# Forward pass of three transformer blocks with mixed attention, 256 tokens

A Trainium2 kernel in Tile, and a series of changes to it. Each change is traced through the code, then its result is given.

The kernel runs 256 tokens, as two groups of 128 partitions, through three blocks: forgetting attention with retention, compressed sparse attention with pooling, and gated linear attention, each followed by an MLP. Weights arrive by DMA from the sync queue and `unit` splits those of the large projections and the MLPs into a high and a low F32R part; `mm3` and `proj_ws` form a product from three matmuls that accumulate in PSUM. The eight PSUM banks are shared by the tags "A" (4), "L" (2) and "T" (2), and SBUF is divided among the pools `one`, `wp` and `sp`, whose tags hold fixed numbers of slots. The Vector, Scalar and GpSimd engines do normalisation, softmax, gating and the splits. Generated semaphores order conflicting accesses (two Tensor engine instructions get queue order only), and a tile's slot is reused only after every access to the earlier tile has finished.

## The inputs

The reference program's inputs, by name, type and shape:

~~~text
x: float32 [1, 256, 1024]
c: float32 [1, 1024]
w_ada: float32 [1, 1024, 6144]
b_ada: float32 [1, 6144]
w_in: float32 [1, 1024, 4104]
b_forget: float32 [1, 8]
q_norm_gain: float32 [1, 64]
k_norm_gain: float32 [1, 64]
fox_out_gain: float32 [1, 8, 64]
ret_out_gain: float32 [1, 4, 128]
w_out: float32 [1, 1024, 1024]
w_mlp_in: float32 [1, 1024, 4096]
w_mlp_out: float32 [1, 4096, 1024]
a_w_in_2: float32 [1, 1024, 1816]
a_cmp_pos_2: float32 [1, 2, 32, 64]
a_cmp_w1_2: float32 [1, 2, 2048, 64]
a_cmp_b1_2: float32 [1, 2, 64]
a_cmp_w2_2: float32 [1, 2, 64, 64]
a_pool_w_2: float32 [1, 4, 128, 128]
a_pool_scale_2: float32 [1, 512]
a_w_out_2: float32 [1, 1024, 1024]
c_w_in_2: float32 [1, 1024, 3088]
c_gate_w2_2: float32 [1, 16, 512]
c_gate_b_2: float32 [1, 512]
c_norm_g_2: float32 [1, 256]
c_w_out_2: float32 [1, 1024, 1024]
ln1_g_2: float32 [2, 1024]
ln1_b_2: float32 [2, 1024]
ln2_g_2: float32 [2, 1024]
ln2_b_2: float32 [2, 1024]
mlp_w1_2: float32 [2, 1024, 4096]
mlp_w2_2: float32 [2, 4096, 1024]
~~~

## The kernel

This version passes the check below.

~~~python
import math
from contextlib import ExitStack
import numpy as np
import concourse.bass as bass
import concourse.tile as tile
from concourse import mybir
from concourse._compat import with_exitstack
F32 = mybir.dt.float32
F32R = mybir.dt.float32r
BF16 = mybir.dt.bfloat16
U8 = mybir.dt.uint8
AF = mybir.ActivationFunctionType
ALU = mybir.AluOpType
AX = mybir.AxisListType
PSUM = bass.MemoryType.PSUM
P = 128
D = 1024
KT = 8
ALPHA = 4 ** 0.25
EPS = 1e-6
LN_EPS = 1e-5
NEG = -1e30
UNIT = 1088
C_ID, C_TRI, C_ONE, C_BTRI, C_SUF, C_MASK, C_GLA = (128 * i for i in range(7))
C_CMPA = 896
C_CMPM = C_CMPA + 32
C_END = C_CMPM + 32
V_C = 0
V_BADA = V_C + 8
V_GMIX = V_BADA + 48
V_GQ = V_GMIX + 8
V_GK = V_GQ + 1
V_BF = V_GK + 1
V_LN = V_BF + 8
V_PSC = V_LN + 64
V_NG = V_PSC + 4
V_POS = V_NG + 8
V_B1 = V_POS + 32
V_END = V_B1 + 2
@with_exitstack
def net(ctx: ExitStack, tc: tile.TileContext, a: dict, out: bass.AP):
    nc = tc.nc
    nc.scalar.preload_act_table_set("natural_log_exp_and_others")
    one = ctx.enter_context(tc.tile_pool(name="one", bufs=1))
    wp = ctx.enter_context(tc.tile_pool(name="wp", bufs=1))
    sp = ctx.enter_context(tc.tile_pool(name="sp", bufs=1))
    ps = ctx.enter_context(tc.tile_pool(name="ps", bufs=1, space=PSUM))
    uid = [0]
    def nm(s):
        uid[0] += 1
        return f"{s}_{uid[0]}"
    def b4(dt=F32, s="b4"):
        return sp.tile([P, 1056], dt, tag="b4", bufs=10, name=nm(s))[:, :1024]
    def b2(dt=F32, s="b2"):
        return sp.tile([P, 512], dt, tag="b2", bufs=14, name=nm(s))
    def aug():
        return sp.tile([P, 1056], F32, tag="b4", bufs=10, name=nm("aug")).rearrange("p (j h n) -> p j h n", j=2, h=8)
    def sm(n, s="sm", dt=F32, p=P):
        return sp.tile([P, n], dt, tag="sm%d" % (32 if n <= 32 else 128), bufs=24 if n <= 32 else 5, name=nm(s))[:p]
    def xt(s="x"):
        return sp.tile([P, 1024], F32, tag="x", bufs=2, name=nm(s))
    def actT(s):
        return sp.tile([P, KT, 256], F32R, tag="actT", bufs=4, name=nm(s))
    def bankA(s="pa"):
        return ps.tile([P, 512], F32, tag="A", bufs=4, name=nm(s))
    def bankL(s="pl"):
        return ps.tile([P, 512], F32, tag="L", bufs=2, name=nm(s))
    def bankT(s="pt"):
        return ps.tile([P, 512], F32, tag="T", bufs=2, name=nm(s))
    V, S, G, T = nc.vector, nc.scalar, nc.gpsimd, nc.tensor
    def tt(o, x, y, op, e=None):
        (e or V).tensor_tensor(o, x, y, op=op)
    def mm(o, l, r, start, stop):
        T.matmul(o, l, r, start=start, stop=stop)
    def mm3(o, lhs, rhs, start, stop):
        (lh, ll), (rh, rl) = lhs, rhs
        mm(o, lh, rl, start, False)
        mm(o, ll, rh, False, False)
        mm(o, lh, rh, False, stop)
    cst = one.tile([P, C_END], F32, name="cst")
    vec = one.tile([P, V_END], F32, name="vec")
    xs = [xt("x0"), xt("x1")]
    nc.sync.dma_start(vec, a["vec"])
    for t in range(2):
        nc.sync.dma_start(xs[t], a["x"][t * P:(t + 1) * P, :])
    nc.sync.dma_start(cst, a["cst"])
    ident = cst[:, C_ID:C_ID + P]
    tri = cst[:, C_TRI:C_TRI + P]
    ones = cst[:, C_ONE:C_ONE + P]
    identb = one.tile([P, P], BF16, name="identb")
    maskb = one.tile([P, P], BF16, name="maskb")
    glam = one.tile([P, P], U8, name="glam")
    G.tensor_copy(identb, ident)
    G.tensor_copy(maskb, cst[:, C_MASK:C_MASK + P])
    G.tensor_copy(glam, cst[:, C_GLA:C_GLA + P])
    def load(src, n, ada=False):
        raw = wp.tile([P, 1024 if ada else UNIT], F32, tag="rada" if ada else "raw", bufs=2 if ada else 3, name=nm("raw"))
        nc.sync.dma_start(raw[:, :n], src)
        return raw[:, :n]
    def unit(src, n, e=None, wide=False):
        if wide:
            raw = b4(s="wraw")[:, :n]
            nc.sync.dma_start(raw, src)
        else:
            raw = load(src, n)
        hi = wp.tile([P, UNIT], F32R, tag="wh", bufs=7, name=nm("wh"))[:, :n]
        lo = wp.tile([P, UNIT], F32R, tag="wl", bufs=7, name=nm("wl"))[:, :n]
        S.copy(hi, raw)
        tt(lo, raw, hi.bitcast(F32), ALU.subtract, e)
        return hi, lo
    def rstd(v, n):
        y = sm(n, "rs")
        w = sm(n, "rw")
        S.activation(w, v, AF.Ln)
        S.activation(y, w, AF.Exp, scale=-0.5)
        if n == 1:
            V.tensor_scalar(w, y, y, v, op0=ALU.mult, op1=ALU.mult)
        else:
            tt(w, y, y, ALU.mult)
            tt(w, w, v, ALU.mult)
        V.tensor_scalar(w, w, -0.5, 1.5, op0=ALU.mult, op1=ALU.add)
        r = sm(n, "rr")
        tt(r, y, w, ALU.mult)
        return r
    def bc(v, n):
        return v.unsqueeze(2).to_broadcast([v.shape[0], v.shape[1], n])
    def g3(x, k):
        return x.rearrange("p (k n) -> p k n", k=k)
    def transposes(src, n=4):
        pt = bankT()
        for i in range(n):
            T.transpose(pt[:, i * P:(i + 1) * P], src[:, i * P:(i + 1) * P], ident)
        return pt
    def split_T(src, t, hi, lo, g=None, b=None, k0=0, nk=8):
        for h in range(nk // 4):
            pt = g3(transposes(src[:, h * 512:(h + 1) * 512]), 4)
            ks = slice(k0 + 4 * h, k0 + 4 * h + 4)
            ho, lo_ = hi[:, ks, t * P:(t + 1) * P], lo[:, ks, t * P:(t + 1) * P]
            if g is None:
                S.copy(ho, pt)
                tt(lo_, pt, ho.bitcast(F32), ALU.subtract)
                continue
            h32 = g3(b2(s="h32"), 4)
            tt(h32, pt, bc(g[:, ks], P), ALU.mult)
            if b is not None:
                tt(h32, h32, bc(b[:, ks], P), ALU.add)
            S.copy(ho, h32)
            tt(lo_, h32, ho.bitcast(F32), ALU.subtract)
    def pair(hi, lo, k, t):
        return hi[:, k, t * P:(t + 1) * P], lo[:, k, t * P:(t + 1) * P]
    class Units:
        def __init__(self, src, idx, ncol, nk):
            self.src, self.idx, self.ncol, self.nk, self.got = src, idx, ncol, nk, {}
        def get(self, k):
            u = k // self.nk
            if u not in self.got:
                hi, lo = unit(self.src[self.idx + u, :, :self.nk * self.ncol], self.nk * self.ncol)
                self.got[u] = (g3(hi, self.nk), g3(lo, self.nk))
            hi, lo = self.got[u]
            return hi[:, k % self.nk], lo[:, k % self.nk]
    def proj_ts(h, us, t, bank=bankA):
        acc = bank("pj")
        for k in range(KT):
            mm3(acc[:, :us.ncol], pair(*h, k, t), us.get(k), k == 0, k == KT - 1)
        return acc
    def proj_ws(h, src, idx, bank=bankA):
        acc = bank("pw")
        for j in range(2):
            hi, lo = unit(src[idx + j, :, :1024], 1024)
            hi, lo = g3(hi, KT), g3(lo, KT)
            o = acc[:, j * 256:(j + 1) * 256]
            for k in range(KT):
                mm(o, hi[:, k], h[1][:, k], k == 0, False)
                mm(o, lo[:, k], h[0][:, k], False, False)
                mm(o, hi[:, k], h[0][:, k], False, k == KT - 1)
        return g3(acc, 2)
    cs = one.tile([P, 8], F32, name="cs")
    e8 = sm(8)
    S.activation(e8, vec[:, V_C:V_C + 8], AF.Exp, scale=-1.0)
    V.tensor_scalar(e8, e8, 1.0, None, op0=ALU.add)
    r8 = sm(8)
    V.reciprocal(r8, e8)
    tt(cs, vec[:, V_C:V_C + 8], r8, ALU.mult)
    modb = one.tile([P, 32], F32, name="modb")
    for i, j in enumerate((0, 1, 3, 4)):
        V.tensor_scalar(modb[:, i * 8:(i + 1) * 8], vec[:, V_BADA + j * 8:V_BADA + j * 8 + 8],
                        1.0 if j in (1, 4) else 0.0, None, op0=ALU.add)
    modc = one.tile([P, 32], F32, name="modc")
    def rms_scale(x, t):
        junk = b4(s="sq")
        ss = sm(1)
        S.activation(junk, x, AF.Square, accum_out=ss)
        v = sm(1)
        V.tensor_scalar(v, ss, 1.0 / D, EPS, op0=ALU.mult, op1=ALU.add)
        return rstd(v, 1)
    xnT = [b4(s="xnT") for _ in range(2)]
    for t in range(2):
        r = rms_scale(xs[t], t)
        xn = b4(s="xn")
        S.activation(xn, xs[t], AF.Identity, scale=r)
        for h in range(2):
            pt = transposes(xn[:, h * 512:(h + 1) * 512])
            S.copy(xnT[t][:, h * 512:(h + 1) * 512], pt)
    hA = (actT("hAh"), actT("hAl"))
    ffw = one.tile([P, 64], F32, name="ffw")
    nc.sync.dma_start(ffw, a["w_ff"])
    accs = {}
    ffp = bankT("ffp")
    h32s = {}
    def modulate(kb):
        raws = [b4(s="rada") for _ in range(2)]
        for i in range(2):
            nc.sync.dma_start(raws[i], a["w_ada_m"][kb, i])
        accA = sm(256, "ada")
        for k in range(KT):
            w = g3(raws[k // 4], 4)[:, k % 4]
            if k == 0:
                V.tensor_scalar(accA, w, cs[:, 0:1], None, op0=ALU.mult)
            else:
                V.scalar_tensor_tensor(accA, w, cs[:, k:k + 1], accA, op0=ALU.mult, op1=ALU.add)
        pm = bankT("pm")
        for j in range(2):
            mm(pm[:, j:j + 1], accA[:, j * P:(j + 1) * P], ones[:, 0:1], True, True)
        for j in range(2):
            tt(modc[:, j * 8 + kb:j * 8 + kb + 1], pm[:, j:j + 1], modb[:, j * 8 + kb:j * 8 + kb + 1], ALU.add)
        h32 = h32s[kb] = sm(256, "h32")
        for t in range(2):
            S.activation(h32[:, t * P:(t + 1) * P], xnT[t][:, kb * P:(kb + 1) * P], AF.Identity,
                         scale=modc[:, 8 + kb:9 + kb], bias=modc[:, kb:kb + 1])
        S.copy(hA[0][:, kb], h32)
        tt(hA[1][:, kb], h32, hA[0][:, kb].bitcast(F32), ALU.subtract)
    def project(kb):
        wa = unit(a["w_in_a"][kb, :, :1024], 1024, G, True)
        wb = unit(a["w_in_a"][kb, :, 1024:1536], 512, G)
        cols = [(w[0][:, c * 512:(c + 1) * 512], w[1][:, c * 512:(c + 1) * 512])
                for w, n in ((wa, 2), (wb, 1)) for c in range(n)]
        for t in range(2):
            for c in range(3):
                if kb == 0:
                    accs[t, c] = bankA("acc") if c < 2 else bankL("acc")
                mm3(accs[t, c], pair(*hA, kb, t), cols[c], kb == 0, kb == KT - 1)
        mm(ffp[0:8, 0:256], ffw[:, kb * 8:kb * 8 + 8], h32s.pop(kb), kb == 0, kb == KT - 1)
    modulate(0)
    for kb in range(KT):
        if kb + 1 < KT:
            modulate(kb + 1)
        project(kb)
    def ada_vec(i, e):
        acc = b4(s="ada")
        for k in range(KT):
            raw = load(a["w_ada_r"][i, k], 1024, True)
            c = cs[:, k:k + 1]
            if k == 0:
                e.tensor_scalar(acc, raw, c, None, op0=ALU.mult)
            elif e is V:
                e.scalar_tensor_tensor(acc, raw, c, acc, op0=ALU.mult, op1=ALU.add)
            else:
                e.tensor_scalar(raw, raw, c, None, op0=ALU.mult)
                tt(acc, acc, raw, ALU.add, e)
        return acc
    def gate_bc(i, j, e):
        acc = ada_vec(i, e)
        for h in range(2):
            row = b2(s="row")[0:1]
            nc.sync.dma_start(row, a["b_gate"][j:j + 1, h * 512:(h + 1) * 512])
            tt(acc[0:1, h * 512:(h + 1) * 512], acc[0:1, h * 512:(h + 1) * 512], row, ALU.add)
        g = b4(s="gate")
        for h in range(2):
            pt = bankT("pg")
            mm(pt, ones, acc[:, h * 512:(h + 1) * 512], True, True)
            S.copy(g[:, h * 512:(h + 1) * 512], pt)
        return g
    def mod_cols(i, j, e):
        acc = ada_vec(i, e)
        pt = bankT("pm")
        for k in range(KT):
            mm(pt[:, k:k + 1], acc[:, k * P:(k + 1) * P], ones[:, 0:1], True, True)
        tt(modc[:, j * 8:j * 8 + 8], pt[:, :8], modb[:, j * 8:j * 8 + 8], ALU.add)
    gq = one.tile([P, 1], F32, name="gq")
    V.tensor_scalar(gq[0:64], vec[0:64, V_GQ:V_GQ + 1], 0.125, None, op0=ALU.mult)
    V.tensor_scalar(gq[64:66], vec[64:66, V_GQ:V_GQ + 1], 1.0, None, op0=ALU.mult)
    logf, fqT, fkT, fv = {}, {}, {}, {}
    def fox_in(t):
        fft = sm(P, "fft", p=8)
        V.tensor_copy(fft, ffp[0:8, t * P:(t + 1) * P])
        res = aug()
        for j in range(2):
            G.memset(res[:, j, :, 64 + j], 1.0)
            S.copy(res[:, j, :, 0:64], g3(accs[t, j], 8))
        fv[t] = b2(s="fv")
        V.tensor_copy(fv[t], accs[t, 2])
        pc = bankT("cum")
        T.transpose(pc[:, 8:16], fft, ident[0:8, 0:8])
        z = sm(8)
        tt(z, pc[:, 8:16], vec[:, V_BF:V_BF + 8], ALU.add)
        w = sm(8)
        S.activation(w, z, AF.Abs)
        S.activation(w, w, AF.Exp, scale=-1.0)
        S.activation(w, w, AF.Ln, bias=1.0)
        lf = one.tile([P, 8], F32, name=f"logf{t}")
        V.scalar_tensor_tensor(lf, z, 0.0, w, op0=ALU.min, op1=ALU.subtract)
        logf[t] = lf
        ss = sm(16)
        for j in range(2):
            sq = b2(s="sq")
            S.activation(g3(sq, 8), res[:, j, :, 0:64], AF.Square)
            V.tensor_reduce(ss[:, j * 8:j * 8 + 8], g3(sq, 8), axis=AX.X, op=ALU.add)
        v = sm(16)
        V.tensor_scalar(v, ss, 1.0 / 64, EPS, op0=ALU.mult, op1=ALU.add)
        r = rstd(v, 16)
        pc = bankT("cum")
        mm(pc[:, :8], tri, lf, True, t == 0)
        if t == 1:
            mm(pc[:, :8], ones, logf[0], False, True)
        for j in range(2):
            x = res[:, j]
            if j == 0:
                V.tensor_copy(x[:, :, 65], pc[:, :8])
            else:
                V.tensor_scalar(x[:, :, 64], pc[:, :8], -1.0, None, op0=ALU.mult)
            tt(x[:, :, 0:64], x[:, :, 0:64], bc(r[:, j * 8:j * 8 + 8], 64), ALU.mult)
        for j, (d, g) in enumerate(((fqT, gq), (fkT, vec[:, V_GK:V_GK + 1]))):
            d[t] = b4(s="fT")
            for h in range(2):
                pt = bankT("fpt")
                for i in range(4):
                    T.transpose(pt[0:66, i * P:(i + 1) * P], res[:, j, 4 * h + i, :], ident)
                S.activation(d[t][0:66, h * 512:(h + 1) * 512], pt[0:66, :], AF.Identity, scale=g[0:66])
    mixed = (actT("mxh"), actT("mxl"))
    gmix = vec[:, V_GMIX:V_GMIX + 8]
    def sigmoid(src, s):
        o = b2(s=s)
        S.activation(o, src, AF.Exp, scale=-1.0)
        S.activation(o, o, AF.Ln, bias=1.0)
        S.activation(o, o, AF.Exp, scale=-1.0)
        return o
    def fox_core(t):
        nk = t + 1
        hb = 4 // nk
        rs = sm(8)
        o = bankA("fo")
        for b in range(8 // hb):
            lg = bankL("lg")
            lg4 = lg.rearrange("p (h k n) -> p h k n", h=hb, k=nk)
            for i in range(hb):
                h = b * hb + i
                for k in range(nk):
                    mm(lg4[:, i, k], fqT[t][0:66, h * P:(h + 1) * P], fkT[k][0:66, h * P:(h + 1) * P], i + k == 0, False)
            mm(lg4[:, :, t], identb, maskb[:, None, :].to_broadcast([P, hb, P]), False, True)
            nmx = sm(4)
            V.tensor_reduce(nmx[:, :hb], g3(lg, hb), axis=AX.X, op=ALU.max, negate=True)
            p = b2(s="p")
            for i in range(hb):
                h = b * hb + i
                S.activation(g3(p, hb)[:, i], g3(lg, hb)[:, i], AF.Exp, bias=nmx[:, i:i + 1],
                             accum_out=rs[:, h:h + 1])
            pt = transposes(p)
            pT = b2(s="pT")
            V.tensor_copy(pT, pt)
            for i in range(hb):
                h = b * hb + i
                for k in range(nk):
                    j = i * nk + k
                    mm(o[:, h * 64:(h + 1) * 64], pT[:, j * P:(j + 1) * P], fv[k][:, h * 64:(h + 1) * 64],
                       k == 0, k == t)
        ri = sm(8)
        V.reciprocal(ri, rs)
        sq = b2(s="sq")
        S.activation(sq, o, AF.Square)
        ss = sm(8)
        V.tensor_reduce(ss, g3(sq, 8), axis=AX.X, op=ALU.add)
        tt(ss, ss, ri, ALU.mult)
        tt(ss, ss, ri, ALU.mult)
        V.tensor_scalar(ss, ss, 1.0 / 64, EPS, op0=ALU.mult, op1=ALU.add)
        r = rstd(ss, 8)
        tt(r, r, ri, ALU.mult)
        fo = b2(s="fo")
        tt(g3(fo, 8), g3(o, 8), bc(r, 64), ALU.mult)
        return fo
    def fox_out(t, fo, fog):
        tt(fo, fo, sigmoid(fog, "sf"), ALU.mult)
        split_T(fo, t, *mixed, g=gmix, k0=0, nk=4)
    rope = b2(s="rope")
    nc.sync.dma_start(rope, a["rope"])
    dec = b4(s="dec")
    nc.sync.dma_start(dec, a["dec"])
    rT, rv = {}, {}
    def ret_rope(t, j, acc):
        cosf = rope[:, t * 256:t * 256 + P][:, None, :].to_broadcast([P, 4, P])
        sinf = rope[:, t * 256 + P:t * 256 + 2 * P]
        x = g3(acc, 4)
        o, w = b2(s="rp"), b2(s="rw")
        tt(g3(o, 4), x, cosf, ALU.mult)
        for h in range(2):
            d, s_ = slice(h * 64, h * 64 + 64), slice(64 - h * 64, 128 - h * 64)
            tt(g3(w, 4)[:, :, d], x[:, :, s_], sinf[:, d][:, None, :].to_broadcast([P, 4, 64]), ALU.mult)
        tt(o, o, w, ALU.add, G)
        pt = transposes(o)
        rT[t, j] = b2(s="rT")
        S.copy(rT[t, j], pt)
    def ret_core(t):
        sts = []
        for m in range(t + 1):
            st = bankL("st")
            for h in range(4):
                hs = slice(h * P, (h + 1) * P)
                mm(st[:, hs], rT[m, 1][:, hs], rT[t, 0][:, hs], True, True)
            sb = b2(s="st")
            tt(g3(sb, 4), g3(st, 4), g3(dec, 4)[:, :, (t - m) * P:(t - m + 1) * P], ALU.mult)
            sts.append(sb)
        o = bankA("ro")
        for h in range(4):
            hs = slice(h * P, (h + 1) * P)
            for m in range(t + 1):
                mm(o[:, hs], sts[m][:, hs], rv[m][:, hs], m == 0, m == t)
        return head_rms(o, 4, 1.0 / P, EPS)
    def head_rms(o, nh, inv, eps):
        sq = b2(s="sq")
        S.activation(sq, o, AF.Square)
        ss = sm(nh)
        V.tensor_reduce(ss, g3(sq, nh), axis=AX.X, op=ALU.add)
        V.tensor_scalar(ss, ss, inv, eps, op0=ALU.mult, op1=ALU.add)
        r = rstd(ss, nh)
        ro = b2(s="ro")
        tt(g3(ro, nh), g3(o, nh), bc(r, 512 // nh), ALU.mult)
        return ro
    def ret_out(t, ro, rg):
        s = sigmoid(rg, "sr")
        tt(s, s, rg, ALU.mult)
        tt(ro, ro, s, ALU.mult)
        split_T(ro, t, *mixed, g=gmix, k0=4, nk=4)
    for t in range(2):
        fox_in(t)
    grp = [Units(a["w_in_b"], 4 * i, 512, 2) for i in range(5)]
    fo, ro = {}, {}
    for t in range(2):
        fo[t] = fox_core(t)
    for j in range(2):
        for t in range(2):
            ret_rope(t, j, proj_ts(hA, grp[j], t))
    for t in range(2):
        acc = proj_ts(hA, grp[2], t)
        rv[t] = b2(s="rv")
        S.copy(rv[t], acc)
    gm = gate_bc(0, 0, V)
    for t in range(2):
        ro[t] = ret_core(t)
    mod_cols(1, 2, V)
    mod_cols(2, 3, V)
    for t in range(2):
        fox_out(t, fo[t], proj_ts(hA, grp[3], t))
    for t in range(2):
        ret_out(t, ro[t], proj_ts(hA, grp[4], t))
    def out_part(src, m, ks):
        us = [unit(src[k], 1024) for k in ks]
        for t in range(2):
            acc = [bankA("wo") for _ in range(2)]
            for (hi, lo), k in zip(us, ks):
                for c in range(2):
                    cs_ = slice(c * 512, (c + 1) * 512)
                    mm3(acc[c], pair(*m, k, t), (hi[:, cs_], lo[:, cs_]), k == ks[0], k == ks[-1])
            yield t, acc
    def mlp(w1a, w1b, w2, h, done):
        NTS = 2
        LATE = 3
        uT = {}
        def relu2(src):
            r = b2(s="relu")
            S.activation(r, src, AF.Relu)
            u = b2(s="sq")
            tt(u, r, r, ALU.mult, G)
            return u
        for t in range(2):
            for p in range(NTS):
                if t == 0:
                    uT[p] = (b2(F32R, "uh"), b2(F32R, "ul"))
                    uT[p, "w"] = Units(w1a, 2 * p, 256, 4)
                acc = proj_ts(h, uT[p, "w"], t, bankL)
                r = sm(256, "ur")
                S.activation(r, acc[:, :256], AF.Relu)
                tt(r, r, r, ALU.mult, G)
                pt = g3(transposes(r, 2)[:, :256], 2)
                ho, lo = (g3(x, 2)[:, :, t * P:(t + 1) * P] for x in uT[p])
                S.copy(ho, pt)
                tt(lo, pt, ho.bitcast(F32), ALU.subtract)
        def m1(p):
            acc = proj_ws(h, w1b, 2 * (p - NTS), bankL)
            u = relu2(acc.rearrange("p a n -> p (a n)"))
            uT[p] = (b2(F32R, "uh"), b2(F32R, "ul"))
            S.copy(uT[p][0], u)
            tt(uT[p][1], u, uT[p][0].bitcast(F32), ALU.subtract)
        ws = {}
        acc = {}
        def m2(p, t):
            for j in range(2):
                f = 2 * p + j
                if f not in ws:
                    ws[f] = unit(w2[f], 1024)
                hi, lo = ws[f]
                sl = slice(j * 256 + t * P, j * 256 + (t + 1) * P)
                for c in range(2):
                    if (t, c) not in acc:
                        acc[t, c] = bankA("m2")
                    cs_ = slice(c * 512, (c + 1) * 512)
                    mm3(acc[t, c], (uT[p][0][:, sl], uT[p][1][:, sl]), (hi[:, cs_], lo[:, cs_]), f == 0, f == 31)
        for p in range(16):
            if p + 2 < 16 and p + 2 >= NTS:
                m1(p + 2)
            if p < 16 - LATE:
                for t in range(2):
                    m2(p, t)
        for t in range(2):
            for p in range(16 - LATE, 16):
                m2(p, t)
            done(t, (acc[t, 0], acc[t, 1]))
    hB = (actT("hBh"), actT("hBl"))
    def add_gated(dst, x, banks, g):
        for c in range(2):
            cs_ = slice(c * 512, (c + 1) * 512)
            w = b2(s="ga")
            tt(w, banks[c], g[:, cs_], ALU.mult)
            tt(dst[:, cs_], w, x[:, cs_], ALU.add)
    for t, acc in out_part(a["w_out"], mixed, (0, 1, 2, 3)):
        add_gated(xs[t], xs[t], acc, gm)
    for t, acc in out_part(a["w_out"], mixed, (4, 5, 6, 7)):
        add_gated(xs[t], xs[t], acc, gm)
        r = rms_scale(xs[t], t)
        xn = b4(s="xn")
        V.tensor_scalar(xn, xs[t], r, None, op0=ALU.mult)
        split_T(xn, t, *hB, g=modc[:, 24:32], b=modc[:, 16:24])
    gf = gate_bc(3, 1, G)
    hC = (actT("hCh"), actT("hCl"))
    def done1(t, banks):
        add_gated(xs[t], xs[t], banks, gf)
        split_T(xs[t], t, *hC)
    mlp(a["m1a"], a["m1b"], a["m1o"], hB, done1)
    def lnv(i):
        return vec[:, V_LN + i * 8:V_LN + i * 8 + 8]
    def ln_bc(i):
        r = []
        for j in range(2):
            x = b4(s="lnb")
            nc.sync.dma_start(x, a["ln_nat"][i + j].unsqueeze(0).to_broadcast([P, 1024]))
            r.append(x)
        return r
    def add_res(y, x, banks, alpha):
        for c in range(2):
            cs_ = slice(c * 512, (c + 1) * 512)
            V.scalar_tensor_tensor(y[:, cs_], x[:, cs_], alpha, banks[c], op0=ALU.mult, op1=ALU.add)
    def layer_norm(banks, x, alpha=ALPHA):
        y = b4(s="y")
        st = sm(12)
        add_res(y, x, banks, alpha)
        for c in range(2):
            cs_ = slice(c * 512, (c + 1) * 512)
            V.bn_stats(st[:, c * 6:c * 6 + 6], y[:, cs_])
        mv = sm(2)
        V.bn_aggr(mv, g3(st, 2))
        v = sm(1)
        V.tensor_scalar(v, mv[:, 1:2], LN_EPS, None, op0=ALU.add)
        r = rstd(v, 1)
        V.tensor_scalar(y, y, mv[:, 0:1], r, op0=ALU.subtract, op1=ALU.mult)
        return y
    def ln_step(t, banks, x, i, nat, h, x_new, alpha=ALPHA):
        z = layer_norm(banks, x, alpha)
        split_T(z, t, *h, g=lnv(i), b=lnv(i + 1))
        tt(x_new, z, nat[0], ALU.mult, G)
        tt(x_new, x_new, nat[1], ALU.add, G)
    nsu = [Units(a["a_in_ts"], 2 * i, n, 4) for i, n in ((0, 256), (1, 268), (2, 268))]
    mixB = (actT("nmh"), actT("nml"))
    vkv = [b2(s="vkv")[:, :256] for _ in range(2)]
    un = [b2(s="un") for _ in range(2)]
    gat = [one.tile([P, 24], F32, name=f"gat{t}") for t in range(2)]
    def nsa_v(t):
        S.copy(vkv[t], proj_ts(hC, nsu[0], t)[:, :256])
    def nsa_u0(t):
        acc = proj_ts(hC, nsu[1], t)
        S.activation(gat[t], acc[:, :24], AF.Exp, scale=-1.0)
        V.tensor_scalar(gat[t], gat[t], 1.0, None, op0=ALU.add)
        V.reciprocal(gat[t], gat[t])
        V.tensor_copy(un[t][:, 0:244], acc[:, 24:268])
    def nsa_u1(t):
        V.tensor_copy(un[t][:, 244:512], proj_ts(hC, nsu[2], t)[:, :268])
    for t in range(2):
        nsa_v(t)
        nsa_u0(t)
    cmpw = [b4(s="cw1") for _ in range(2)]
    for j in range(2):
        nc.sync.dma_start(cmpw[j], a["cmp_w1"][j])
    cw2 = one.tile([64, P], F32, name="cw2")
    nc.sync.dma_start(cw2, a["cmp_w2"])
    acc = proj_ws(hC, a["a_in_ws"], 0)
    stk = b4(s="stk").rearrange("p (k g n) -> p k g n", k=2, g=2)
    for g in range(2):
        src = acc[64 * g:64 * g + 64]
        S.copy(stk[0:64, :, g, :], src)
        V.tensor_copy(stk[64:128, :, g, 0:255], src[:, :, 1:256])
    acc = proj_ws(hC, a["a_in_ws"], 2)
    kTg = [b2(s="kTg") for _ in range(2)]
    for g in range(2):
        (S.copy if g == 0 else V.tensor_copy)(kTg[g][0:64], acc[64 * g:64 * g + 64].rearrange("p a n -> p (a n)"))
    qTn = [b4(s="qTn") for _ in range(2)]
    for b in range(2):
        acc = proj_ws(hC, a["a_in_ws"], 4 + 2 * b)
        for t in range(2):
            for par in range(2):
                src = acc[64 * par:64 * par + 64, :, t * P:(t + 1) * P]
                dst = qTn[t][0:64].rearrange("p (h n) -> p h n", h=8)[:, 4 * b + par:4 * b + par + 3:2]
                if par == 0:
                    S.activation(dst, src, AF.Identity, scale=0.125)
                else:
                    V.tensor_scalar(dst, src, 0.125, None, op0=ALU.mult)
    blk = b4(s="blk")[:, :960].rearrange("p (k l g i) -> p k l g i", k=2, l=16, g=2)
    for j in range(2):
        for g in range(2):
            s0 = stk[:, j, g, :]
            src = bass.AP(s0.tensor, s0.offset, [s0.ap[0], [2, 16], [16, 15]])
            tt(blk[:, j, :, g, :], src, bc(vec[:, V_POS + 16 * j:V_POS + 16 * j + 16], 15), ALU.add)
    ph = bankT("ph")
    for j in range(2):
        for l in range(16):
            mm(ph[0:64, j * 30:j * 30 + 30], cmpw[j][:, l * 64:(l + 1) * 64],
               blk[:, j, l].rearrange("p g i -> p (g i)"), l == 0, l == 15)
    hx, hw = sm(60, p=64), sm(60, p=64)
    for j in range(2):
        V.tensor_scalar(hx[:, j * 30:j * 30 + 30], ph[0:64, j * 30:j * 30 + 30],
                        vec[0:64, V_B1 + j:V_B1 + j + 1], None, op0=ALU.add)
    tt(hw, hx, hx, ALU.mult)
    V.tensor_scalar(hw, hw, 0.044715, 1.0, op0=ALU.mult, op1=ALU.add)
    tt(hw, hw, hx, ALU.mult)
    S.activation(hw, hw, AF.Exp, scale=-2.0 * math.sqrt(2.0 / math.pi))
    V.tensor_scalar(hw, hw, 1.0, None, op0=ALU.add)
    hr = sm(60, p=64)
    V.reciprocal(hr, hw)
    tt(hx, hx, hr, ALU.mult)
    pk = bankT("pk")
    mm(pk[0:64, 0:30], cw2[:, 0:64], hx[:, 0:30], True, True)
    for g in range(2):
        mm(pk[0:15, 64 + 64 * g:128 + 64 * g], hx[:, 30 + 15 * g:45 + 15 * g], cw2[:, 64:128], True, True)
    kcT = sm(30, "kcT", p=64)
    V.tensor_copy(kcT, pk[0:64, 0:30])
    vcm = one.tile([15, P], F32, name="vcm")
    V.tensor_copy(vcm, pk[0:15, 64:192])
    def nsa_core(t):
        nk = t + 1
        gv = gat[t].rearrange("p (h b) -> p h b", b=3)
        sc = bankT("sc")
        sc3 = sc[:, 0:120].rearrange("p (h c) -> p h c", h=8)
        for h in range(8):
            mm(sc3[:, h], qTn[t][0:64, h * P:(h + 1) * P], kcT[:, 15 * (h // 4):15 * (h // 4) + 15], True, True)
        w = sm(120)
        w3 = w.rearrange("p (h c) -> p h c", h=8)
        tt(w3, sc3, cst[:, C_CMPA + 16 * t:C_CMPA + 16 * t + 15][:, None, :].to_broadcast([P, 8, 15]), ALU.add)
        mx = sm(8)
        V.tensor_reduce(mx, w3, axis=AX.X, op=ALU.max)
        tt(w3, w3, bc(mx, 15), ALU.subtract)
        S.activation(w, w, AF.Exp)
        tt(w3, w3, cst[:, C_CMPM + 16 * t:C_CMPM + 16 * t + 15][:, None, :].to_broadcast([P, 8, 15]), ALU.mult)
        fc = sm(8)
        V.tensor_reduce(fc, w3, axis=AX.X, op=ALU.add)
        V.tensor_scalar(fc, fc, 1e-30, None, op0=ALU.max)
        V.reciprocal(fc, fc)
        tt(fc, fc, gv[:, :, 0], ALU.mult)
        tt(w3, w3, bc(fc, 15), ALU.mult)
        pcT = b4(s="pcT")
        for b in range(2):
            pt = bankT("pct")
            for i in range(4):
                T.transpose(pt[0:15, i * P:(i + 1) * P], w3[:, 4 * b + i, :], ident)
            S.copy(pcT[0:15, b * 512:(b + 1) * 512], pt[0:15, :])
        for g in range(2):
            o = bankA("no")
            oP = [o[64 * par:64 * par + 64, 0:256].rearrange("p (a n) -> p a n", a=2) for par in range(2)]
            for par in range(2):
                rhs = g3(pcT[0:15, g * 512:(g + 1) * 512], 4)[:, par:par + 3:2]
                mm(oP[par], vcm[:, g * 64:g * 64 + 64], rhs, True, False)
            pTs = [[b2(s="npT") for _ in range(nk)] for _ in range(2)]
            for i in range(0, 4, 2 // nk):
                hs = list(range(i, i + 2 // nk))
                lg = bankL("nl")
                lg5 = lg.rearrange("p (h b k n) -> p h b k n", h=len(hs), b=2, k=nk)
                for n, hh in enumerate(hs):
                    h = 4 * g + hh
                    rhs = g3(kTg[g][0:64], 2)[:, :, 0:nk * P]
                    mm(lg5[:, n].rearrange("p b k n -> p b (k n)"), qTn[t][0:64, h * P:(h + 1) * P], rhs, n == 0, False)
                md = lg5[:, :, :, t].rearrange("p h b n -> p (h b) n")
                mm(md, identb, maskb[:, None, :].to_broadcast([P, 2 * len(hs), P]), False, True)
                nm_ = sm(4)
                nb = 2 * len(hs)
                V.tensor_reduce(nm_[:, :nb], g3(lg, nb), axis=AX.X, op=ALU.max, negate=True)
                p = b2(s="np")
                rs = sm(4)
                for q in range(nb):
                    S.activation(g3(p, nb)[:, q], g3(lg, nb)[:, q], AF.Exp, bias=nm_[:, q:q + 1],
                                 accum_out=rs[:, q:q + 1])
                f = sm(4)
                V.reciprocal(f[:, :nb], rs[:, :nb])
                h0 = 4 * g + i
                tt(f[:, :nb].rearrange("p (h b) -> p h b", b=2), f[:, :nb].rearrange("p (h b) -> p h b", b=2),
                   gv[:, h0:h0 + len(hs), 1:3], ALU.mult)
                tt(g3(p, nb), g3(p, nb), bc(f[:, :nb], 512 // nb), ALU.mult)
                pt = transposes(p).rearrange("p (h b k n) -> p h b k n", h=len(hs), b=2, k=nk)
                for n, hh in enumerate(hs):
                    for br in range(2):
                        for k in range(nk):
                            pass
                for br in range(2):
                    for k in range(nk):
                        dst = g3(pTs[br][k], 4)[:, i:i + len(hs)]
                        (S.copy if (br + k) % 2 else V.tensor_copy)(dst, pt[:, :, br, k])
            for br in range(2):
                for k in range(nk):
                    for par in range(2):
                        rhs = g3(pTs[br][k], 4)[:, par:par + 3:2]
                        mm(oP[par], vkv[k][:, br * P + g * 64:br * P + g * 64 + 64], rhs, False, br == 1 and k == t)
            ho, lo = (m[:, 2 * g:2 * g + 2, t * P:(t + 1) * P] for m in mixB)
            src = g3(o[:, 0:256], 2)
            S.copy(ho, src)
            tt(lo, src, ho.bitcast(F32), ALU.subtract)
    for t in range(2):
        nsa_core(t)
    for t in range(2):
        nsa_u1(t)
    poA, poB = b4(s="poA"), b2(s="poB")
    nc.sync.dma_start(poA, a["poolc"][:, 0:1024])
    nc.sync.dma_start(poB, a["poolc"][:, 1024:1536])
    pw = b2(s="pw")
    nc.sync.dma_start(pw, a["pool_w"])
    for g in range(4):
        gs = slice(g * P, (g + 1) * P)
        pr = bankA("pr")
        mm(pr[:, 0:P], un[0][:, gs], poA[:, g * 256:g * 256 + P], True, True)
        mm(pr[:, P:256], un[0][:, gs], poA[:, g * 256 + P:g * 256 + 256], True, False)
        mm(pr[:, P:256], un[1][:, gs], poB[:, gs], False, True)
        rT_ = sm(256, "prT")
        V.tensor_copy(rT_, pr[:, :256])
        py = bankA("py")
        mm(py[:, :256], pw[:, gs], rT_, True, True)
        sc_ = vec[:, V_PSC + g:V_PSC + g + 1]
        S.activation(mixB[0][:, 4 + g], py[:, :256], AF.Identity, scale=sc_)
        V.scalar_tensor_tensor(mixB[1][:, 4 + g], py[:, :256], sc_, mixB[0][:, 4 + g].bitcast(F32),
                               op0=ALU.mult, op1=ALU.subtract)
    hD = (actT("hDh"), actT("hDl"))
    for t, acc in out_part(a["a_out"], mixB, (4, 5, 6, 7)):
        add_res(xs[t], xs[t], acc, ALPHA)
    nat = ln_bc(0)
    for t, acc in out_part(a["a_out"], mixB, (0, 1, 2, 3)):
        ln_step(t, acc, xs[t], 0, nat, hD, xs[t], 1.0)
    hE = (actT("hEh"), actT("hEl"))
    nat2 = ln_bc(2)
    mlp(a["m2a"], a["m2b"], a["m2o"], hD, lambda t, b: ln_step(t, b, xs[t], 2, nat2, hE, xs[t]))
    gw2 = b2(s="gw2")
    nc.sync.dma_start(gw2[0:17], a["gla_w2"])
    mixC = (actT("gmh"), actT("gml"))
    gv_u = [Units(a["c_in_v0"], 0, 272, 4), Units(a["c_in_v1"], 0, 512, 2), Units(a["c_in_v2"], 0, 256, 4)]
    vt = [b4(s="vt") for _ in range(2)]
    loga, E, Ei, kuE, bl = {}, {}, {}, {}, {}
    def gla_a(t):
        acc = proj_ts(hE, gv_u[0], t)
        av = sm(16)
        V.tensor_copy(av, acc[:, 0:16])
        S.copy(vt[t][:, 0:256], acc[:, 16:272])
        pt = bankT("pa")
        T.transpose(pt[0:16, 0:P], av, ident)
        aT = sm(P, "aT", p=17)
        G.memset(aT, 1.0)
        V.tensor_copy(aT[0:16], pt[0:16, 0:P])
        z = bankA("gz")
        mm(z, aT, gw2[0:17], True, True)
        w = b2(s="gw")
        S.activation(w, z, AF.Abs)
        S.activation(w, w, AF.Exp, scale=-1.0)
        S.activation(w, w, AF.Ln, bias=1.0)
        V.scalar_tensor_tensor(w, z, 0.0, w, op0=ALU.min, op1=ALU.subtract)
        loga[t] = w
        pb = bankA("gb")
        for h in range(4):
            hs = slice(h * P, (h + 1) * P)
            mm(pb[:, hs], w[:, hs], cst[:, C_BTRI:C_BTRI + P], True, True)
        E[t], Ei[t] = b2(s="E"), b2(s="Ei")
        S.activation(E[t], pb, AF.Exp)
        S.activation(Ei[t], pb, AF.Exp, scale=-1.0)
        bl_ = sm(4)
        V.tensor_copy(bl_, g3(pb, 4)[:, :, 63])
        kuE[t] = sm(256, "kuE")
        for h in range(4):
            S.activation(kuE[t][:, h * 64:h * 64 + 64], pb[:, h * P:h * P + 64], AF.Exp, scale=-1.0,
                         bias=bl_[:, h:h + 1])
    def gla_v(t, i):
        c0, n = ((256, 512), (768, 256))[i - 1]
        acc = proj_ts(hE, gv_u[i], t)
        (S.copy if i == 1 else V.tensor_copy)(vt[t][:, c0:c0 + n], acc[:, :n])
    gla_a(0)
    gla_v(0, 1)
    gla_a(1)
    gla_v(1, 1)
    for t in range(2):
        gla_v(t, 2)
    ktT = [b2(s="ktT") for _ in range(2)]
    kuT = [sm(256, "kuT") for _ in range(2)]
    qtT = [b2(s="qtT") for _ in range(2)]
    kT0 = b2(s="kT0")
    for b in range(2):
        acc = proj_ws(hE, a["c_in_k"], 2 * b)
        for t in range(2):
            src = acc[:, :, t * P:(t + 1) * P]
            hs = slice(2 * b, 2 * b + 2)
            tt(g3(ktT[t], 4)[:, hs], src, g3(Ei[t], 4)[:, hs], ALU.mult)
            tt(g3(kuT[t], 4)[:, hs], src[:, :, 0:64], g3(kuE[t], 4)[:, hs], ALU.mult)
        S.copy(g3(kT0, 4)[:, 2 * b:2 * b + 2], acc[:, :, 0:P])
    sf = bankA("sf")
    mm(sf, cst[:, C_SUF:C_SUF + P], loga[0], True, True)
    sfe = b2(s="sfe")
    S.activation(sfe, sf, AF.Exp)
    ks = b2(s="ks")
    tt(ks, transposes(kT0), sfe, ALU.mult)
    state = b4(s="state")
    for b in range(2):
        pst = bankA("pst")
        for i in range(2):
            h = 2 * b + i
            mm(pst[:, i * 256:(i + 1) * 256], ks[:, h * P:(h + 1) * P], vt[0][:, h * 256:(h + 1) * 256], True, True)
        S.copy(state[:, b * 512:(b + 1) * 512], pst)
    for b in range(2):
        acc = proj_ws(hE, a["c_in_q"], 2 * b)
        for t in range(2):
            hs = slice(2 * b, 2 * b + 2)
            V.scalar_tensor_tensor(g3(qtT[t], 4)[:, hs], acc[:, :, t * P:(t + 1) * P], P ** -0.5, g3(E[t], 4)[:, hs],
                                   op0=ALU.mult, op1=ALU.mult)
    go = {}
    def gla_core(t):
        pa = bankL("att")
        po = bankT("off")
        for h in range(4):
            hs = slice(h * P, (h + 1) * P)
            mm(pa[:, hs], ktT[t][:, hs], qtT[t][:, hs], True, True)
            mm(po[0:64, h * 64:h * 64 + 64], kuT[t][:, h * 64:h * 64 + 64], qtT[t][:, h * P + 64:(h + 1) * P],
               True, True)
        at = b2(s="at")
        G.memset(at, 0.0)
        V.copy_predicated(g3(at, 4), glam[:, None, :].to_broadcast([P, 4, P]), g3(pa, 4))
        S.copy(g3(at[0:64], 4)[:, :, 64:128], g3(po[0:64, 0:256], 4))
        if t == 1:
            qx = b2(s="qx")
            G.tensor_copy(g3(qx, 4)[:, :, 0:64], g3(qtT[1], 4)[:, :, 0:64])
            tt(g3(qx, 4)[:, :, 64:128], g3(qtT[1], 4)[:, :, 64:128],
               g3(E[1], 4)[:, :, 63:64].to_broadcast([P, 4, 64]), ALU.mult)
        res = []
        for b in range(2):
            o = bankA("go")
            for i in range(2):
                h = 2 * b + i
                os_ = slice(i * 256, (i + 1) * 256)
                mm(o[:, os_], at[:, h * P:(h + 1) * P], vt[t][:, h * 256:(h + 1) * 256], True, t == 0)
                if t == 1:
                    mm(o[:, os_], qx[:, h * P:(h + 1) * P], state[:, h * 256:(h + 1) * 256], False, True)
            res.append(head_rms(o, 2, 1.0 / 256, LN_EPS))
        return res
    for t in range(2):
        go[t] = gla_core(t)
    ru = [Units(a["c_in_r"], 4 * i, 512, 2) for i in range(2)]
    for b in range(2):
        for t in range(2):
            acc = proj_ts(hE, ru[b], t)
            s = sigmoid(acc, "gs")
            tt(s, s, acc, ALU.mult)
            tt(s, s, go[t][b], ALU.mult)
            split_T(s, t, *mixC, g=vec[:, V_NG:V_NG + 8], k0=4 * b, nk=4)
    hF = (actT("hFh"), actT("hFl"))
    for t, acc in out_part(a["c_out"], mixC, (0, 1, 2, 3)):
        add_res(xs[t], xs[t], acc, ALPHA)
    nat = ln_bc(4)
    for t, acc in out_part(a["c_out"], mixC, (4, 5, 6, 7)):
        ln_step(t, acc, xs[t], 4, nat, hF, xs[t], 1.0)
    natF = ln_bc(6)
    def final(t, banks):
        z = layer_norm(banks, xs[t])
        for c in range(2):
            cs_ = slice(c * 512, (c + 1) * 512)
            tt(z[:, cs_], z[:, cs_], natF[0][:, cs_], ALU.mult)
            tt(z[:, cs_], z[:, cs_], natF[1][:, cs_], ALU.add)
            nc.sync.dma_start(out[t * P:(t + 1) * P, cs_], z[:, cs_])
    mlp(a["m3a"], a["m3b"], a["m3o"], hF, final)
def _constants():
    f = np.float32
    j = np.arange(P)
    c = np.zeros((P, C_END), f)
    c[:, C_ID:C_ID + P] = np.eye(P)
    c[:, C_TRI:C_TRI + P] = j[:, None] <= j[None, :]
    c[:, C_ONE:C_ONE + P] = 1.0
    same = (j[:, None] // 64) == (j[None, :] // 64)
    c[:, C_BTRI:C_BTRI + P] = ((j[:, None] <= j[None, :]) & same) / 16.0
    c[:, C_SUF:C_SUF + P] = (j[:, None] > j[None, :]) / 16.0
    c[:, C_MASK:C_MASK + P] = np.where(j[:, None] >= j[None, :], 0.0, NEG)
    c[:, C_GLA:C_GLA + P] = (j[:, None] <= j[None, :]) & same
    end = np.arange(15) * 16 + 31
    for t in range(2):
        ok = end[None, :] <= (t * P + j)[:, None]
        c[:, C_CMPA + 16 * t:C_CMPA + 16 * t + 15] = np.where(ok, 0.0, NEG)
        c[:, C_CMPM + 16 * t:C_CMPM + 16 * t + 15] = ok
    inv = (10000.0 ** (-np.arange(0, P, 2, dtype=f) / f(P))).astype(f)
    ang = (np.arange(256, dtype=f)[:, None] * inv[None, :]).astype(f)
    cos, sin = np.cos(ang).astype(f), np.sin(ang).astype(f)
    rope = np.concatenate([cos, cos, -sin, sin], 1).reshape(2, P, 256).transpose(1, 0, 2).reshape(P, 512)
    lg = np.log(1.0 - 2.0 ** (-5.0 - np.arange(4)))
    diff = (np.arange(256)[None, :] - j[:, None]).astype(np.float64)
    dec = np.where(diff[:, None, :] >= 0, np.exp(np.maximum(diff, 0)[:, None, :] * lg[None, :, None]), 0.0) * P ** -0.5
    A = np.zeros((4, 256, 256))
    for g, w in enumerate((2, 4, 8, 16)):
        for t in range(256):
            A[g, t, max(0, t - w + 1):t + 1] = 1.0 / min(t + 1, w)
            A[g, t, t] -= 1.0
    AT = A.transpose(2, 0, 1)
    pool = np.concatenate([AT[:P].reshape(P, 1024), AT[P:, :, P:].reshape(P, 512)], 1)
    return c, rope.astype(f), dec.reshape(P, 1024).astype(f), pool.astype(f)
def _arrays(i):
    f = np.float32
    A = np.ascontiguousarray
    i = {k: np.asarray(v) for k, v in i.items()}
    c, rope, dec, pool = _constants()
    def cols(v, n):
        return v.reshape(n, P).T
    def ts(w, nk):
        n = w.shape[1]
        return w.reshape(KT // nk, nk, P, n).transpose(0, 2, 1, 3).reshape(KT // nk, P, nk * n)
    def ws(w):
        n = w.shape[1] // P
        return w.reshape(KT, P, n, P).transpose(2, 1, 0, 3).reshape(n, P, 1024)
    def pad(us):
        m = max(u.shape[2] for u in us)
        return np.concatenate([np.pad(u, ((0, 0), (0, 0), (0, m - u.shape[2]))) for u in us], 0)
    v = np.zeros((P, V_END), f)
    v[:, V_C:V_C + 8] = cols(i["c"][0], 8)
    v[:, V_BADA:V_BADA + 48] = cols(i["b_ada"][0], 48)
    v[:, V_GMIX:V_GMIX + 4] = cols(i["fox_out_gain"][0].reshape(-1), 4)
    v[:, V_GMIX + 4:V_GMIX + 8] = cols(i["ret_out_gain"][0].reshape(-1), 4)
    v[:, V_GQ:V_GQ + 2] = 1.0
    v[0:64, V_GQ] = i["q_norm_gain"][0]
    v[0:64, V_GK] = i["k_norm_gain"][0]
    v[:, V_BF:V_BF + 8] = i["b_forget"][0][None]
    lns = [i[n][l] for l in range(2) for n in ("ln1_g_2", "ln1_b_2", "ln2_g_2", "ln2_b_2")]
    for n, x in enumerate(lns):
        v[:, V_LN + 8 * n:V_LN + 8 * n + 8] = cols(x, 8)
    v[:, V_PSC:V_PSC + 4] = cols(i["a_pool_scale_2"][0], 4)
    v[:, V_NG:V_NG + 8] = np.tile(cols(i["c_norm_g_2"][0], 2), (1, 4))
    v[:, V_POS:V_POS + 32] = i["a_cmp_pos_2"][0].reshape(2, 16, P).transpose(2, 0, 1).reshape(P, 32)
    v[0:64, V_B1:V_B1 + 2] = i["a_cmp_b1_2"][0].T
    wa = i["w_ada"][0]
    m = wa[:, :2048].reshape(2, 4, P, 2, KT, P).transpose(4, 0, 2, 1, 3, 5).reshape(KT, 2, P, 1024)
    rest = wa.reshape(KT, P, 6, 1024)[:, :, (2, 3, 4, 5)].transpose(2, 0, 1, 3)
    wi = i["w_in"][0]
    fq, fk, fv, fog = (wi[:, 512 * n:512 * n + 512] for n in range(4))
    ff = wi[:, 2048:2056]
    rq, rk, rv, rg = (wi[:, 2056 + 512 * n:2056 + 512 * n + 512] for n in range(4))
    aw = i["a_w_in_2"][0]
    kv = aw[:, 512:1280].reshape(1024, 6, P)
    gu = aw[:, 1280:]
    cw = i["c_w_in_2"][0]
    r = {
        "x": i["x"][0], "vec": v, "cst": c, "rope": rope, "dec": dec, "poolc": pool,
        "w_ada_m": m, "w_ada_r": rest,
        "b_gate": i["b_ada"][0].reshape(6, 1024)[[2, 5]],
        "w_in_a": np.concatenate([fq, fk, fv], 1).reshape(KT, P, 1536),
        "w_ff": ff.reshape(KT, P, 8).transpose(1, 0, 2).reshape(P, 64),
        "w_in_b": np.concatenate([ts(w, 2) for w in (rq, rk, rv, fog, rg)], 0),
        "w_out": i["w_out"][0].reshape(KT, P, D),
        "ln_nat": np.stack(lns),
        "a_in_ts": pad([ts(np.concatenate([kv[:, 3], kv[:, 5]], 1), 4), ts(gu[:, :268], 4), ts(gu[:, 268:], 4)]),
        "a_in_ws": ws(np.concatenate([kv[:, 0], kv[:, 1], kv[:, 2], kv[:, 4], aw[:, :512]], 1)),
        "cmp_w1": i["a_cmp_w1_2"][0].reshape(2, 16, P, 64).transpose(0, 2, 1, 3).reshape(2, P, 1024),
        "cmp_w2": i["a_cmp_w2_2"][0].transpose(1, 0, 2).reshape(64, P),
        "pool_w": i["a_pool_w_2"][0].transpose(1, 0, 2).reshape(P, 512),
        "a_out": i["a_w_out_2"][0].reshape(KT, P, D),
        "gla_w2": np.concatenate([i["c_gate_w2_2"][0], i["c_gate_b_2"]], 0),
        "c_in_v0": ts(np.concatenate([cw[:, 3072:3088], cw[:, 1024:1280]], 1), 4),
        "c_in_v1": ts(cw[:, 1280:1792], 2),
        "c_in_v2": ts(cw[:, 1792:2048], 4),
        "c_in_k": ws(cw[:, 512:1024]), "c_in_q": ws(cw[:, 0:512]),
        "c_in_r": np.concatenate([ts(cw[:, 2048:2560], 2), ts(cw[:, 2560:3072], 2)], 0),
        "c_out": i["c_w_out_2"][0].reshape(KT, P, D),
    }
    for n, (w1, w2) in enumerate(((i["w_mlp_in"][0], i["w_mlp_out"][0]),
                                  (i["mlp_w1_2"][0], i["mlp_w2_2"][0]),
                                  (i["mlp_w1_2"][1], i["mlp_w2_2"][1]))):
        r[f"m{n + 1}a"] = np.concatenate([ts(w1[:, 256 * p:256 * p + 256], 4) for p in range(2)], 0)
        r[f"m{n + 1}b"] = ws(w1[:, 512:])
        r[f"m{n + 1}o"] = w2.reshape(32, P, D)
    return {k: A(x.astype(f, copy=False)) for k, x in r.items()}
def kernel(**inputs):
    import concourse.bacc as _bacc
    from concourse.bass_utils import run_bass_kernel_spmd as _run
    nc = _bacc.Bacc("TRN2", target_bir_lowering=False, num_devices=1)
    arrays, aps = {}, {}
    for name, x in _arrays(inputs).items():
        arrays[f"in_{name}_dram"] = x
        aps[name] = nc.dram_tensor(f"in_{name}_dram", x.shape, F32, kind="ExternalInput").ap()
    out = nc.dram_tensor("out_0_dram", (256, D), F32, kind="ExternalOutput").ap()
    with tile.TileContext(nc) as tc:
        net(tc, aps, out)
    r = _run(nc, [arrays], core_ids=[0])
    return r.results[0]["out_0_dram"].reshape(1, 256, D)
~~~

## The check

Each version is built for the chip and then run in the instruction-level simulator with its race detector on. The run must end, and the outputs must be finite and agree with the reference within bounds. A version can fail by a data race (a PSUM bank conflict among them), a semaphore race, a deadlock, NaN or inf, wrong values, a read of memory that it has not written, or a refusal by the build. The simulator fills memory that was never written with NaN and refuses most reads of bytes that still belong to an earlier tile. Tile gives a tile its slot at its first write; tiles of one tag take their slots in the order in which the code first writes them, while other ready work may be reordered; a deadlock over slots is found when the kernel is built.

## Change 1, to the kernel above

~~~diff
--- before.py
+++ after.py
@@ -50,11 +50,11 @@
         uid[0] += 1
         return f"{s}_{uid[0]}"
     def b4(dt=F32, s="b4"):
-        return sp.tile([P, 1056], dt, tag="b4", bufs=10, name=nm(s))[:, :1024]
+        return sp.tile([P, 1056], dt, tag="b4", bufs=8, name=nm(s))[:, :1024]
     def b2(dt=F32, s="b2"):
         return sp.tile([P, 512], dt, tag="b2", bufs=14, name=nm(s))
     def aug():
-        return sp.tile([P, 1056], F32, tag="b4", bufs=10, name=nm("aug")).rearrange("p (j h n) -> p j h n", j=2, h=8)
+        return sp.tile([P, 1056], F32, tag="b4", bufs=8, name=nm("aug")).rearrange("p (j h n) -> p j h n", j=2, h=8)
     def sm(n, s="sm", dt=F32, p=P):
         return sp.tile([P, n], dt, tag="sm%d" % (32 if n <= 32 else 128), bufs=24 if n <= 32 else 5, name=nm(s))[:p]
     def xt(s="x"):
@@ -103,8 +103,8 @@
             nc.sync.dma_start(raw, src)
         else:
             raw = load(src, n)
-        hi = wp.tile([P, UNIT], F32R, tag="wh", bufs=7, name=nm("wh"))[:, :n]
-        lo = wp.tile([P, UNIT], F32R, tag="wl", bufs=7, name=nm("wl"))[:, :n]
+        hi = wp.tile([P, UNIT], F32R, tag="wh", bufs=6, name=nm("wh"))[:, :n]
+        lo = wp.tile([P, UNIT], F32R, tag="wl", bufs=6, name=nm("wl"))[:, :n]
         S.copy(hi, raw)
         tt(lo, raw, hi.bitcast(F32), ALU.subtract, e)
         return hi, lo
~~~

The change lowers the slot count of tag "b4" from 10 to 8, in both `b4` and `aug`, and that of "wh" and "wl" from 7 to 6. Two things are to be checked: whether eight "b4" slots cover every tile still to be read when the next is first written, and whether six "wh"/"wl" slots cover the units held together in `gla_a`/`gla_v` and the tail of `mlp`.

In the `modulate` loop tag "b4" holds two `xnT` and two `raws`, or two `xnT` and one `wraw`. `dec` is loaded before the `fox_in` calls and read until `ret_core(1)`. When `fox_in(1)` first writes its last `fT` tile, `dec`, `res`, two `fqT` and two `fkT` are unfinished: six. When `blk` is first written, two `cmpw`, `stk` and two `qTn` are still to be read: with `blk`, six again. The later groups, such as two `lnb` with `y` or two `vt` with `state`, hold three. Slots go out in code order, so eight cover every first write.

Each unit takes one "wh" and one "wl" slot. `gla_a(0)` fills the 2 units of `gv_u[0]` and `gla_v(0, 1)` the 4 of `gv_u[1]`; `gla_a(1)` and `gla_v(1, 1)` read them before `gv_u[2]` is filled. That is six.

In `mlp`, `LATE = 3` makes pairs 13 to 15 hold f = 26 to 31 from t = 0 to t = 1. These are six units too, and `done` between them calls no `unit`. Six slots suffice exactly, and no write waits on a later one.

Verdict: it passes the check.

Result: the version passed the check.

## Change 2, on top of change 1

~~~diff
--- before.py
+++ after.py
@@ -208,7 +208,7 @@
     ffp = bankT("ffp")
     h32s = {}
     def modulate(kb):
-        raws = [b4(s="rada") for _ in range(2)]
+        raws = [sp.tile([P, 1024], F32, tag="ra0", bufs=4, name=nm("rada")) for _ in range(2)]
         for i in range(2):
             nc.sync.dma_start(raws[i], a["w_ada_m"][kb, i])
         accA = sm(256, "ada")
~~~

The change moves the two `raws` tiles of `modulate` from tag "b4" to a new tag "ra0" with four slots of 1024 columns. Two things are to be checked: whether each "ra0" slot is refilled only after the `accA` operations have read its earlier tile, and whether all SBUF pools, with "ra0" added, fit in the usable bytes of a partition.

Each `modulate(kb)` first writes two "ra0" tiles, so with four slots the pair of call kb + 2 takes the slots of call kb. The Vector operations for k = 0 to 3 read `raws[0]`, and those for k = 4 to 7 read `raws[1]`. A slot's release depends on every access to its tile, so the sync DMA that refills it waits for the fourth of these reads. The reads themselves need `cs` and `accA`. In the tag of `accA`, five slots face three unfinished tiles: the previous `h32`, `accA` and the new `h32`. No read waits on a later "ra0" tile.

`one` takes 7,072 B and `wp`, with six "wh" and six "wl", 73,472 B. In `sp`, "b4" takes 8 × 4,224 = 33,792 B, "b2" 28,672 B, the small tags 8,192 B, "x" 8,192 B, "actT" 32,768 B and "ra0" 16,384 B, together 128,000 B. The total is 208,544 B, inside the about 208 KiB that the Trainium skill's SBUF page states as usable. The tiles left in "b4" still peak at six of eight.

Verdict: it passes the check.

Result: the version passed the check.

## Change 3, to the kernel above

~~~diff
--- before.py
+++ after.py
@@ -208,7 +208,7 @@
     ffp = bankT("ffp")
     h32s = {}
     def modulate(kb):
-        raws = [b4(s="rada") for _ in range(2)]
+        raws = [sp.tile([P, 1024], F32, tag="ra0", bufs=4, name=nm("rada")) for _ in range(2)]
         for i in range(2):
             nc.sync.dma_start(raws[i], a["w_ada_m"][kb, i])
         accA = sm(256, "ada")
~~~

The change gives the two `raws` tiles of `modulate` their own tag "ra0" with four slots of 1024 columns, and keeps every other slot count. Two things are to be checked: whether the sum of all SBUF tags, "ra0" included, stays within the usable bytes of a partition, and whether each "ra0" tile is fully read into `accA` before its slot is written again.

The pools are opened as `one`, `wp`, `sp`. `one` takes 7,072 B per partition, of which `cst` is 3,840 B. In `wp`, "raw" takes 3 × 4,352 B, "rada" 2 × 4,096 B, and "wh" and "wl" 7 × 4,352 B each: 82,176 B. The Trainium skill's SBUF page gives about 208 KiB usable, 212,992 B, so less than 124,000 B is left for `sp`.

In `sp`, ten "b4" slots of 1056 F32 columns take 42,240 B, fourteen "b2" 28,672 B, the two small tags 8,192 B, two "x" 8,192 B and four "actT" 32,768 B. These make 120,064 B, under what is left. Taking `raws` out of "b4" frees none of its ten slots, and "ra0" adds 4 × 4,096 = 16,384 B. `sp` now asks for 136,448 B, more than 12,000 B too much, so it cannot be placed.

The refill of "ra0" is ordered: eight Vector operations read a pair into `accA`, and the DMA of the call after next waits for them. That order does not help a pool without an address; the build stops at `sp`.

Verdict: the build refuses it.

Result: the version was refused by the build.

~~~text
ValueError: Not enough space for pool "sp" with 133.25 kb per partition, max_allocated=0 in MemoryType.SB. There was 120.6875 kb per partition left
  Pool allocated at kernel.py:46
  line 999, in kernel: net(tc, aps, out)
~~~
